# A change to a kernel

A Trainium2 kernel in Tile for eight cores. Each change is traced through the code before it is run; then its result is given, and at the end why.

## The inputs

From the reference program:

~~~python
D_MODEL = 1024
BATCH = 1
SEQ = 1024
DEPTH = 2
GRID_W = 64
CTX_LEN = 256
HEAD_DIM = 64
A_HEADS = (3 * D_MODEL) // (8 * HEAD_DIM)
A_WIDTH = A_HEADS * HEAD_DIM
B_WIDTH = D_MODEL // 4
HYENA_ORDER = 2
C_HEADS = (3 * D_MODEL) // (8 * HEAD_DIM)
C_KV_HEADS = 2
C_WIDTH = C_HEADS * HEAD_DIM
C_KV_WIDTH = C_KV_HEADS * HEAD_DIM
MIX_WIDTH = A_WIDTH + B_WIDTH + C_WIDTH
SPLIT_SIZES = (A_WIDTH, A_WIDTH, A_WIDTH, A_WIDTH, (HYENA_ORDER + 1) * B_WIDTH, B_WIDTH, C_WIDTH, C_KV_WIDTH, C_KV_WIDTH, C_WIDTH)
IN_WIDTH = 4 * A_WIDTH + (HYENA_ORDER + 2) * B_WIDTH + 2 * C_WIDTH + 2 * C_KV_WIDTH
NA_KH = 8
NA_KW = 16
WINDOW = 128
C_BLOCK = 128
ROPE_BASE = 10000.0
HY_EMB = 33
HY_BANDS = (HY_EMB - 1) // 2
HY_FILTER_WIDTH = 64
HY_SHORT = 3
HY_FAST_DECAY = 0.3
HY_SLOW_DECAY = 1.5
HY_TARGET = 1e-2
RMS_EPS = 1e-6
NEG_INF = -1e30
kernel_name = 'hybrid_natten_hyena_swa_prefix_block'
_drawn_inputs = setup_float32
def setup_float32(seed: int = 0) -> dict:
    key = jax.random.key(0)
    ks = jax.random.split(key, 22)
    f32 = jnp.float32
    def nrm(k, shape, s):
        return s * jax.random.normal(k, shape, f32)
    return {
        'x': nrm(ks[0], (BATCH, SEQ, D_MODEL), 1.0),
        'c': nrm(ks[1], (BATCH, D_MODEL), 1.0),
        'ctx': nrm(ks[2], (BATCH, CTX_LEN, D_MODEL), 1.0),
        'c_ctx': nrm(ks[3], (D_MODEL,), 1.0),
        'norm_g': 1.0 + nrm(ks[4], (DEPTH, D_MODEL), 0.02),
        'w_ada': nrm(ks[5], (DEPTH, D_MODEL, 3 * D_MODEL), 0.5 * D_MODEL ** -0.5),
        'b_ada': nrm(ks[6], (DEPTH, 3 * D_MODEL), 0.01),
        'w_in': nrm(ks[7], (DEPTH, D_MODEL, IN_WIDTH), D_MODEL ** -0.5),
        'w_out': nrm(ks[8], (DEPTH, MIX_WIDTH, D_MODEL), MIX_WIDTH ** -0.5),
        'na_rpb': nrm(ks[9], (DEPTH, A_HEADS, 2 * NA_KH - 1, 2 * NA_KW - 1), 0.1),
        'hy_conv_w': nrm(ks[10], (DEPTH, HY_SHORT, (HYENA_ORDER + 1) * B_WIDTH), HY_SHORT ** -0.5),
        'hy_conv_b': nrm(ks[11], (DEPTH, (HYENA_ORDER + 1) * B_WIDTH), 0.01),
        'hy_w1': nrm(ks[12], (DEPTH, HY_EMB, HY_FILTER_WIDTH), 1.0),
        'hy_b1': nrm(ks[13], (DEPTH, HY_FILTER_WIDTH), 0.1),
        'hy_freq1': 1.0 + nrm(ks[14], (DEPTH, HY_FILTER_WIDTH), 0.01),
        'hy_w2': nrm(ks[15], (DEPTH, HY_FILTER_WIDTH, HY_FILTER_WIDTH), HY_FILTER_WIDTH ** -0.5),
        'hy_b2': nrm(ks[16], (DEPTH, HY_FILTER_WIDTH), 0.1),
        'hy_freq2': 1.0 + nrm(ks[17], (DEPTH, HY_FILTER_WIDTH), 0.01),
        'hy_w3': nrm(ks[18], (DEPTH, HY_FILTER_WIDTH, 2 * HYENA_ORDER * B_WIDTH), HY_FILTER_WIDTH ** -0.5),
        'hy_d': nrm(ks[19], (DEPTH, HYENA_ORDER, B_WIDTH), 0.3),
        'sink': nrm(ks[20], (DEPTH, C_HEADS), 1.0),
        'final_g': 1.0 + nrm(ks[21], (D_MODEL,), 0.02),
    }
def setup_float32(seed=0):
    import zlib
    import numpy as np
    out = dict(_drawn_inputs(seed))
    spreads = {}
    factors = {'ctx': 3.101,
     'norm_g': 4.897,
     'b_ada': 3.219,
     'na_rpb': 53.8,
     'hy_conv_b': 5.076,
     'hy_freq1': 2.859,
     'hy_freq2': 8.0,
     'sink': 8.0,
     'final_g': 7.619}
    for name, (base, spread) in spreads.items():
        noise = np.random.default_rng([zlib.crc32(name.encode()), seed]).standard_normal(out[name].shape)
        drawn = base * np.exp(spread * noise) if base else spread * noise
        out[name] = jnp.asarray(drawn.astype(out[name].dtype))
    for name, factor in factors.items():
        out[name] = (out[name] * factor).astype(out[name].dtype)
    return out
def setup_inputs():
    return {k: jnp.asarray(v).astype(jnp.bfloat16) for k, v in setup_float32(0).items()}
~~~

## The kernel

This version passes the check below. Parts that the changes do not touch are left out, as marked.

~~~python
import math
import numpy as np
import concourse.bass as bass
from concourse import mybir
F16 = mybir.dt.float16
BF = mybir.dt.bfloat16
F32 = mybir.dt.float32
AF = mybir.ActivationFunctionType
OP = mybir.AluOpType
AX = mybir.AxisListType
G8 = [list(range(8))]
NEG = -30000.0
# ... lines 13 to 19 left out
def dft_tables(L):
    H, N = L // 2, 2 * L
# ... lines 22 to 49 left out
def filter_feats(L, n):
# ... lines 51 to 60 left out
    dec = np.exp(-t[:, None] * deltas[None, :])
# ... lines 62 to 67 left out
def rope_tables():
# ... lines 69 to 75 left out
    R = np.zeros((64, 64))
# ... lines 77 to 103 left out
def kernel(tc, ins, outs):
    nc = tc.nc
    pid = nc.partition_id()
    isH = pid // 6
    is7 = pid // 7
    why = "derived from a core index in 0..7"
    head = nc.s_assert_within(pid - isH - is7, 0, 5, skip_runtime_bounds_check_because=why)
    v, a, g, te, sy = nc.vector, nc.scalar, nc.gpsimd, nc.tensor, nc.sync
# ... lines 112 to 118 left out
    d_small = const(small_consts(), "c_small")
    d_conv, d_filt, d_wr = const(conv_np, "c_conv"), const(filt_np, "c_filt"), const(wr_np, "c_wr")
    d_convc, d_filtc, d_wrc = const(convc_np, "c_convc"), const(filtc_np, "c_filtc"), const(wrc_np, "c_wrc")
    d_z = const(np.concatenate([z_np[:, :512], zc_np[:, :128], z_np[:, 512:], zc_np[:, 128:]], 1), "c_z")
# ... lines 123 to 125 left out
    with tc.sbuf_pool(name="pers", bufs=1) as pool:
        T = lambda name, shape, dt: pool.tile(shape, dt, name=name)
        W = [T(f"W{l}", [128, 8, 512], BF) for l in range(2)]
        Wo_t = T("Wo", [128, 8, 1024], BF)
# ... lines 130 to 133 left out
        dec = T("dec", [128, 1280], F16)
        hft = T("hft", [128, 8704], F16)
        hftc = T("hftc", [128, 640], F16)
        s21 = T("s21", [128, 512], F16)
        wrt = [T("wr", [1, 640], F16), T("wrc", [1, 256], F16)]
        hw1 = T("w1", [66, 2, 64], BF)
        hw2 = T("w2", [128, 2, 64], BF)
        hw3 = [T(f"w3{l}", [128, 2, 2, 2, 16], BF) for l in range(2)]
        hdr = [T(f"dr{l}", [1, 2, 2, 16], BF) for l in range(2)]
        ksnd = T("ksnd", [128, 8, 704], F16)
        krcv = T("krcv", [128, 8, 704], F16)
        small = T("small", [128, 3, 128], F16)
        identb = T("identb", [128, 128], BF)
        ones_bf = T("ones_bf", [128, 128], BF)
        eps = T("eps", [128, 1], F32)
        vB = T("vB", [128, 72], F32)
        vC = T("vC", [128, 24], F32)
        vD = T("vD", [128, 8], F32)
        silc = T("silc", [128, 16], F16)
        wada_t = T("wada", [128, 8, 384], BF)
# ... lines 154 to 158 left out
        yT = T("yT", [128, 8, 172], F16)
        yall = T("yall", [128, 8, 172], F16)
        rpbr = T("rpbr", [30, 32], BF)
        rpbT = T("rpbT", [32, 30], F16)
        sink = T("sink", [1, 2], BF)
        one_rowb = T("one_rowb", [1, 128], BF)
# ... lines 165 to 182 left out
        def load_w(l, eng, js=(2, 3, 0, 1, 4, 5, 6, 7)):
            p3 = pid // 3
            att = [(0, pid), (2560, pid), (384, pid), (2944, p3), (768, pid), (3072, p3), (1152, pid), (3200, pid)]
            for j in js:
                base, mul = att[j]
                hb = 1536 + 256 * (j // 2) + 64 * (j % 2)
                at6 = base + 64 * (6 if mul is pid else 2)
                step7 = 64 if mul is pid else 0
                col = nc.s_assert_within(mul * 64 + isH * (hb - at6) + is7 * (128 - step7) + base, 0, 3520,
                                         skip_runtime_bounds_check_because=why)
                last = eng.dma_start(
                    out=W[l][:, :, j * 64:(j + 1) * 64],
                    in_=ins["w_in"][l][:, bass.ds(col, 64)].rearrange("(k p) n -> p k n", p=128),
                )
            return last
        def load_wo(l, eng):
            for (r0, src, n) in ((0, 0, 64), (64, 640, 64)):
                eng.dma_start(
                    out=Wo[l][r0:r0 + 64, 0:6, :],
                    in_=ins["w_out"][l][src:src + 384, :].rearrange("(s p) n -> p s n", p=64),
                )
            eng.dma_start(
                out=Wo[l][:, 6:8, :],
                in_=ins["w_out"][l][384:640, :].rearrange("(s p) n -> p s n", p=128),
            )
        def load_wada(l, eng):
            for k0 in (0, 4):
                eng.dma_start(
                    out=wada[l][:, k0:k0 + 4, :],
                    in_=ins["w_ada"][l, k0 * 128:(k0 + 4) * 128, :].rearrange("(k p) n -> p k n", p=128),
                )
# ... lines 214 to 230 left out
        def gather_h(hl, n0):
            with tc.collective(replica_groups=G8, shared_outs=[hbuf[0][:], hbuf[1][:]], sems=2) as cc:
                for h, o, n in ((0, 0, n0), (1, n0, 640)):
                    cc.remote_dma_broadcast_einops(hbuf[h][:, :, 0:n], hl[:, o:o + n], remote_sem=cc.sems[h], repeat="R p f -> S p R f")
                for h in range(2):
                    cc.wait_inc(cc.sems[h], 16, acquire=[hbuf[h][:]])
        pin = tc.keep_in_program_order
        def warm(pool_, n, tag):
            d = pool_.tile([128, 512], F32, name="warm", tag=tag)
            for _ in range(n):
                pin(te.matmul(d[:, 0:384], lhsT=ident, rhs=small[:].rearrange("p a b -> p (a b)"), start=True, stop=True))
        spm = {}
        for l, nm, nh in ((0, "m", 4), (0, "c", 1), (1, "m", 4)):
            spm[l, nm] = (T(f"PM{l}{nm}", [128, 2, 2, nh, 64], F16), T(f"rn{l}{nm}", [128, 2, 32], F32), T(f"dv{l}{nm}", [1, 64], F16))
        def mlp(sp, pm_, pp, zt, s2):
            fqs, s1 = [], []
            for l in range(2):
# ... lines 248 to 253 left out
                s1.append(sp.tile([128, 640], F16, name=f"s1{l}"))
            for q in range(2):
                for l in range(2):
                    w = 640 if l == 0 else 512
                    dst = (s1, s2)[q][l]
                    pq = pm_.tile([128, 1024], F32, name="mlp") if l == 0 else pp.tile([128, 512], F32, name="mlp1", tag="q1")
# ... lines 260 to 272 left out
        def time_filters(l, sp, psb, s2, dec, tags={}):
            if True:
                A = lambda name, shape, dt: sp.tile(shape, dt, name=name + str(l), tag=tags.get(name, name + str(l)), bufs=2 if tags.get(name) == "xsm" else 1)
                for L in (1024, 256)[:2 - l]:
                    H, nb = L // 2, L // 128
                    nh = nb // 2
                    nm = "m" if L == 1024 else "c"
# ... lines 280 to 320 left out
        def spectrum(l, psb):
            if True:
                for L in (1024, 256)[:2 - l]:
                    H, nb = L // 2, L // 128
                    nh = nb // 2
                    nm = "m" if L == 1024 else "c"
# ... lines 327 to 336 left out
                    for j0 in (8, 0, 16) if nh > 1 else (0,):
# ... lines 338 to 345 left out
                        v.tensor_mul(ksnd[:, 6:8, o0 + j0 * 32:o0 + (j0 + n) * 32].rearrange("p h (j c) -> p j h c", j=n),
                                     pk[:, 0:n].rearrange("p j (h c) -> p j h c", h=2), rn[:].unsqueeze(1).to_broadcast([128, n, 2, 32]))
                with tc.collective(replica_groups=G8, shared_outs=[krcv[:]], sems=1) as cc:
                    (recv,) = cc.sems
                    cc.remote_dma_broadcast_einops(krcv[:], ksnd[:], remote_sem=recv, rearrange="R p S f -> S p R f")
                    cc.wait_inc(recv, 16, acquire=[krcv[:]])
        class psy:
            dma_start = staticmethod(lambda **k: pin(sy.dma_start(**k)))
        kview = lambda o0, n: krcv[:, :, o0:o0 + n * 32].rearrange("p R (j o c) -> p o j R c", j=n, o=2)
        Km, Kc = kview(0, 17), kview(544, 5)
        def bias_table(l, pb, prp):
            if l == 0:
                te.transpose(prp[0:32, 0:30], rpbr[:], identb[0:30, 0:30])
                v.tensor_copy(rpbT[:], prp[0:32, 0:30])
            BT, BI = BTs[l], BIs[l]
# ... lines 361 to 368 stand in the diff
            g.memset(BI[64:128, 0, :], NEG)
        def tok(k, lo, n):
            return hall[k // 4][:, lo:lo + n, k % 4, 0:128]
        def ctx(k, lo, n):
            return hctx[:, k, lo:lo + n, :].rearrange("p r t -> p (r t)")
        def attention1(l, wp, psS, psM, nvg=0, tick=lambda: None):
            ctxq = l == 0
            Wl = W[l]
            pend = []
            if True:
                if l == 0:
                    g.memset(qA[64:128, :], 0.0)
                    g.memset(qC[0:64, :], 0.0)
                def flush():
# ... lines 383 to 395 left out
                segs = [(128, 0, lambda k: tok(k, 0, 4), 512), (128, 512, lambda k: tok(k, 4, 4), 512), (128, 1024, cx_, 256),
# ... lines 397 to 399 left out
                def mm(ps, sg, ks):
# ... lines 401 to 417 left out
                tiles = [psS.tile([128, 1024], F32, name="S", tag="S") for _ in range(2)]
                banks = [t[:, o:o + 512] for t in tiles for o in (0, 512)]
                for ps, sg in zip(banks, segs):
                    mm(ps, sg, range(4))
                for ps, sg in zip(banks, segs):
                    mm(ps, sg, range(4, 8))
                    flush()
                    evac(ps, sg)
                    tick()
                for sg in segs[4:]:
                    ps = psS.tile([128, 1024], F32, name="S", tag="S")
                    mm(ps, sg, range(8))
                    flush()
                    evac(ps, sg)
                    tick()
                flush()
# ... lines 434 to 439 stand in the diff
            ps = psM.tile([128, 512], F32, name="ps", tag="mm")
            n = 256 if (t < 8 or ctxq) else 128
            for k in range(8):
                lhsT = tok(k, t, 1).squeeze(1) if t < 8 else ctx(k, 4 * (t - 8), 4)
                te.matmul(ps[:, 0:n], lhsT=lhsT, rhs=Wl[:, k, 256:256 + n], start=(k == 0), stop=(k == 7))
            a.activation(V[:, t, :], ps[:, 0:128], AF.Copy)
            if n == 256:
                th = wp.tile([128, 128], F32, name="th")
                a.activation(th[:], ps[:, 128:256], AF.Tanh, scale=0.5)
                v.scalar_tensor_tensor(SG[:, t, :], th[:], 1.0, ps[:, 128:256], OP.add, OP.mult)
        def attention2(l, nvg=0):
            ctxq = l == 0
            with tc.sbuf_pool(name=f"at{l}", bufs=1) as ap_, tc.sbuf_pool(name=f"atw{l}", bufs=2) as wp, \
                    tc.psum_pool(name=f"aps{l}", bufs=2) as psS, tc.psum_pool(name=f"apm{l}", bufs=1) as psM, \
                    tc.psum_pool(name=f"apt{l}", bufs=2) as psT, tc.psum_pool(name=f"apo{l}", bufs=1) as psO:
                A = lambda name, shape, dt: ap_.tile(shape, dt, name=name + str(l))
                BT, BI = BTs[l], BIs[l]
                def s1(u):
                    q = (qA if u["pb"] == 0 else qC)[:, u["q0"]:u["q0"] + 128]
                    S = psS.tile([128, 1024], F32, name="S", tag="S")
# ... lines 460 to 468 left out
                    nm = wp.tile([128, 1], F32, name="nm", bufs=4)
# ... lines 470 to 490 left out
                def s3(u):
                    pb, blocks = u["pb"], u["blocks"]
                    if pb == 0:
                        ycur[0] = wp.tile([128, 128], F16, name="y", bufs=3)
                    y = ycur[0]
                    nb = len(blocks)
                    O = psO.tile([128, 64], F32, name="O")
                    for i, (vt, nr) in enumerate(blocks):
                        te.matmul(O[:], lhsT=u["PS"][0:nr, i, :], rhs=V[0:nr, vt, pb:pb + 64], start=(i == 0), stop=(i == nb - 1))
                    ri = wp.tile([128, 1], F32, name="ri", bufs=4)
                    v.reciprocal(ri[:], u["sm"][:])
                    v.scalar_tensor_tensor(y[:, pb:pb + 64], O[:], ri[:], SG[:, u["t"], pb:pb + 64], OP.mult, OP.mult)
                    if pb:
                        finish(y, u["dst"])
                cx = [(1024, 256, None, [(8, 128), (9, 128)])]
                def finish(y, dst):
                    py = psM.tile([128, 128], F16, name="py", tag="mm")
                    te.transpose(py[:], y[:], ident)
# ... lines 509 to 519 stand in the diff
                    nrows = k0b - k0 + 8
                    x0 = k0 - 2 * i + 7
                    B = BI if nrows == 9 else BT[:, x0:x0 + 8, :]
                    Bf = B.rearrange("p r c -> p (r c)")
                    segs = cx + [(k0 * 64, 256, Bf[:, 0:256], [(k0 // 2, 128), (k0 // 2 + 1, 128)])]
                    rest = [(k0 // 2 + 2, 128), (k0 // 2 + 3, 128)]
                    if nrows == 9:
                        rest.append((k0 // 2 + 4, 64))
                    segs.append((k0 * 64 + 256, nrows * 64 - 256, Bf[:, 256:nrows * 64], rest))
                    units.append(dict(pb=0, t=i, q0=i * 128, segs=segs))
                    segs = list(cx)
                    if i > 0:
                        segs.append(((i - 1) * 128, 128, small[:, 1, :], [(i - 1, 128)]))
                    segs.append((i * 128, 128, None, [(i, 128)]))
                    if i < 7:
# ... lines 535 to 545 stand in the diff
                    if l == 0 and n == 8:
# ... lines 547 to 554 stand in the diff
                    if 0 <= n - 2 < len(units):
                        s2(units[n - 2])
                    if 0 <= n - 3:
                        s3(units[n - 3])
        def hyena_sets(l, E):
            if True:
                A = lambda name, shape, dt: E["hp"].tile(shape, dt, name=name + str(l))
                def psb(shape, dt=F32):
                    return E["ps"].tile(shape, dt, name="b", tag="b")
                def conv_set(L, K_, tb, f, nstep):
                    nm = "m" if L == 1024 else "c"
                    H = L // 2
                    nh = H // 128
                    W_ = lambda n: E["wp"].tile([128, nh, 128], F16, name=f"{n}{nm}")
                    U, fold = {}, {}
                    rc = lambda ap: ap.rearrange("p f (R c) -> p f R c", c=16)
                    def mm(ps, c0, o, ks):
                        for k in ks:
                            te.matmul(ps[:, 0:nstep], lhsT=W[l][:, k, c0:c0 + 128], rhs=f(k, o), start=(k == 0), stop=(k == 7))
                    def proj(*t3s):
                        tl = [(t3, o, psb([128, 512])) for t3 in t3s for o in range(0, L, nstep)]
                        for t3, o, ps in tl:
                            mm(ps, t3 * 128, o, range(4))
                        for t3 in t3s:
                            proj2(t3, [(o, ps) for (tt, o, ps) in tl if tt == t3])
                    def proj2(t3, tl):
                        xs = E["wp"].tile([128, L + 2], F16, name=f"xs{nm}", tag=f"xs{nm}", bufs=2)
                        u = U[t3] = E["hp"].tile([128, L], F16, name=f"u{nm}{t3}", tag=f"u{nm}") if t3 < 2 else hU2[nm]
                        v.memset(xs[:, 0:1], 0.0)
                        v.memset(xs[:, L + 1:L + 2], 0.0)
                        for o, ps in tl:
# ... lines 586 to 600 stand in the diff
                        for par in range(2):
                            pt_ = psb([128, nh, 128], F16)
                            for b in range(nh):
                                te.transpose(pt_[:, b, :], e[:, par, b * 128:(b + 1) * 128], ident)
                            a.activation(ft_[:, par], pt_[:], AF.Copy, scale=1.0 / 32)
                            E.get("tick", lambda: None)()
                    def gate(o):
                        gx = U["g"] = hgx[nm]
                        ps = psb([128, 512])
                        for k in range(8):
                            te.matmul(ps[:, 0:nstep], lhsT=W[l][:, k, 384:512], rhs=f(k, o), start=(k == 0), stop=(k == 7))
                        a.activation(gx[:, o:o + nstep], ps[:, 0:nstep], AF.Silu)
                        v.tensor_mul(gx[:, o:o + nstep], gx[:, o:o + nstep], U[2][:, o:o + nstep])
                    def dft(o, vcur):
                        X, Y = [], []
# ... lines 616 to 620 left out
                            xx = E["wp"].tile([128, nh, 128], F16, name=f"X{ti}{nm}", tag=f"X{ti}{nm}")
# ... lines 622 to 654 left out
                            c_ = E["wp"].tile([128, nh, 128], F16, name=f"PQ{j}{nm}", tag=f"PQ{j}{nm}")
# ... lines 656 to 673 left out
                        Pc = E["wp"].tile([128, H], F32, name=f"Pc{nm}", tag=f"xs{nm}", bufs=2)
                        a.activation(Pc[:], pq[0][:, 0:H], AF.Copy)
                        lo = E["wp"].tile([128, H], F16, name=f"lo{nm}", tag=f"PQ0{nm}")
                        hi = E["wp"].tile([128, H], F16, name=f"hi{nm}", tag=f"PQ1{nm}")
# ... lines 678 to 689 left out
                    yield
                    y0 = dft(0, fold[0])
                    yield
                    gate(0)
                    yield
                    vn = idft_tok(y0)
                    yield
                    if L > nstep:
                        gate(nstep)
                    yield
                    y1 = dft(1, vn)
                    yield
                    idft_out(y1)
                    yield
# ... lines 704 to 709 stand in the diff
                if at and step in at:
                    at[step]()
        def hyena1(l, E, sets, at=None):
            steps(sets, "MCMMCC" if l == 0 else "MMM", at)
        def hyena2(l, E, sets):
# ... lines 715 to 722 stand in the diff
            hp, wp, ps = tc.sbuf_pool(name=f"hy{l}{part}", bufs=1), tc.sbuf_pool(name=f"hw{l}{part}", bufs=1), tc.psum_pool(name=f"hps{l}{part}", bufs=nb)
            return hp, wp, ps
        def part1(l, hsets, E):
            def ticker(sp, psp, tag):
                gen = time_filters(0, sp, lambda shape, dt=F32: psp.tile(shape, dt, name=tag, tag=tag), s20, dec)
                return gen, lambda *a_: next(gen, None)
            with tc.If(pid < 6) as cmp:
                with tc.sbuf_pool(name=f"aq{l}", bufs=2) as wp, tc.psum_pool(name=f"aqs{l}", bufs=2) as psS, tc.psum_pool(name=f"aqm{l}", bufs=2) as psM:
                    gen, tick = ticker(wp, psM, "tf")
                    attention1(l, wp, psS, psM, NVG, tick)
                    list(gen)
# ... lines 734 to 739 stand in the diff
                    list(gen)
                    E.pop("tick")
        def part2(l, hsets, E):
            with tc.If(pid < 6) as cmp:
                attention2(l, NVG)
            with cmp.Else():
                hp, wp, ps = arm_pools(l, 2)
                with hp as E["hp"], wp as E["wp"], ps as E["ps"]:
                    hyena2(l, E, hsets)
        NVG = 5
        arms = {}
        for l in range(2):
            E = {}
# ... lines 753 to 806 stand in the diff
                pv = pp.tile([128, 16], BF, name="pv", tag="s")
                te.transpose(pv[:], rowsA[:], identb[0:16, 0:16])
                pin(a.activation(ss[:, 2:4], ss[:, 0:2], AF.Sqrt, bias=eps[:], scale=1.0 / 1024))
                pin(a.activation(silc[:], pv[:], AF.Silu))
                v.reciprocal(ss[:, 4:6], ss[:, 2:4])
                v.tensor_scalar(xn[:], xl[:], ss[:, 4:5], None, OP.mult)
                v.tensor_scalar(cn[:], cl[:], ss[0:32, 5:6], None, OP.mult)
                pt = pp.tile([128, 8, 128], F16, name="pt")
                ptc = pp.tile([128, 8, 32], F16, name="ptc", tag="q1")
                for k in range(8):
                    te.transpose(pt[:, k, :], xn[:, k * 128:(k + 1) * 128], ident)
                for k in range(8):
                    te.transpose(ptc[:, k, :], cn[:, k * 128:(k + 1) * 128], small[0:32, 0, 0:32])
                pa = pp.tile([128, 8], F32, name="pa", tag="s")
                ada(0, pa, hlt[:, 640:652].unsqueeze(1))
# ... lines 822 to 845 left out
                for k in range(8):
# ... lines 847 to 850 left out
                    else:
                        v.tensor_scalar(hk[:, :, 0:128], hk[:, :, 0:128], M0[:, 8 + k:9 + k], M0[:, k:k + 1], OP.mult, OP.add)
                    g.tensor_scalar(hctx[:, k], hk[:, :, 128:160], M1[:, 8 + k:9 + k], M1[:, k:k + 1], OP.mult, OP.add)
                for c, n in ((4096, 2048), (6144, 2560), (0, 2048), (2048, 2048)):
                    psy.dma_start(out=hft[:, c:c + n], in_=d_filt[:, c:c + n])
                psy.dma_start(out=hftc[:], in_=d_filtc[:])
                psy.dma_start(out=wrt[0][:], in_=d_wr[:])
                psy.dma_start(out=wrt[1][:], in_=d_wrc[:])
                g.tensor_copy(role[0:1, 0:8192:2048], hft[0:1, 2048:2052])
                with tc.If(pid < 6) as cmp:
                    psy.dma_start(out=oh, in_=d_oh[:])
                with cmp.Else():
                    psy.dma_start(out=hconv[:, 0:4], in_=d_conv[:, 0:4])
                    psy.dma_start(out=hconv[:, 4:6], in_=d_conv[:, 4:6])
                    psy.dma_start(out=hconvc, in_=d_convc[:])
                for l in range(2):
# ... lines 867 to 875 stand in the diff
            with tc.psum_pool(name="wp0", bufs=1) as wpool:
                warm(wpool, 12, "w")
# ... lines 878 to 883 stand in the diff
                    pin(te.transpose(ptx[:, k, :], xl[:, k * 128:(k + 1) * 128], identb[:]))
                for k in range(8):
                    pin(te.transpose(ptcx[:, k, :], cl[:, k * 128:(k + 1) * 128], identb[0:32, 0:32]))
                a.activation(xT[:, :, 0:128], ptx[:], AF.Copy)
                a.activation(xT[:, :, 128:160], ptcx[:], AF.Copy)
        for l in range(2):
            E, hsets = arms[l]
            if l == 0:
                part2(l, hsets, E)
            else:
                with tc.If(pid < 6) as cmp:
                    with tc.sbuf_pool(name=f"aq{l}", bufs=2) as wp, tc.psum_pool(name=f"aqs{l}", bufs=2) as psS, tc.psum_pool(name=f"aqm{l}", bufs=2) as psM:
                        attention1(l, wp, psS, psM)
                    attention2(l)
# ... lines 898 to 911 stand in the diff
                sqb = TT("sqb", [128, 8, 160], BF)
# ... lines 913 to 921 stand in the diff
                    po = pp.tile([128, 160], F32, name="po")
                    for r in range(8):
                        te.matmul(po[:, 0:n], lhsT=Wo[l][:, r, m * 128:(m + 1) * 128], rhs=yall[:, r, 0:n], start=(r == 0), stop=(r == 7))
                    for vv, c0, c1 in rng:
                        v.scalar_tensor_tensor(xT[:, m, c0:c1], po[:, c0:c1], mod[l, vv][:, 16 + m:17 + m], xT[:, m, c0:c1], OP.mult, OP.add)
                    a.activation(sqb[:, m, 0:n], xT[:, m, 0:n], AF.Square)
                    for vv, c0, c1 in rng:
                        gcol = mod[1, vv][:, 8 + m:9 + m] if l == 0 else vB[:, 16 + m:17 + m]
                        g.tensor_scalar(xa[:, m, c0:c1], xT[:, m, c0:c1], gcol, 0.0, OP.mult, OP.add)
                for m in range(8):
                    te.matmul(pss[:, 0:n], lhsT=ones_bf[:], rhs=sqb[:, m, 0:n], start=(m == 0), stop=(m == 7))
                a.activation(lnv[:, 0:n], pss[:, 0:n], AF.Sqrt, bias=eps[:], scale=1.0 / 1024)
                v.reciprocal(rstd[:, 0:n], lnv[:, 0:n])
                if l == 0:
                    hlt = TT("hl", [128, 1280], F16)
                    hl = hlt[:].rearrange("p (k t) -> p k t", k=8)
                    xr = TT("xr", [128, 8, 160], F32)
                    for k in range(8):
                        v.tensor_mul(xr[:, k, :], xa[:, k, :], rstd[:])
                        for vv, c0, c1 in rng:
                            sh = mod[1, vv][:, k:k + 1]
                            if k % 2 == 0:
# ... lines 944 to 949 stand in the diff
                    g.tensor_copy(Wo_t[:, 0:8:6, 0], hall[1][:, 0, 3, 0:2])
                    load_wo(1, sy)
                    for k in range(8):
                        g.tensor_copy(hctx[:, k], hall[k // 4][:, :, k % 4, 128:160])
                else:
                    outT = TT("outT", [128, 8, 128], BF)
                    outM = TT("outM", [128, 1024], BF)
                    outG = TT("outG", [128, 8, 1024], BF)
                    pf = pp.tile([128, 8, 128], BF, name="pf", bufs=1)
                    for k in range(8):
                        v.tensor_mul(outT[:, k, :], xa[:, k, 0:128], rstd[:, 0:128])
                        te.transpose(pf[:, k, :], outT[:, k, :], identb[:])
                    v.tensor_copy(outM[:].rearrange("p (k c) -> p k c", k=8), pf[:])
                    with tc.collective(replica_groups=G8, shared_outs=[outG[:]], sems=1) as cc:
                        (recv,) = cc.sems
                        cc.remote_dma_broadcast_einops(outG[:], outM[:], remote_sem=recv, repeat="R p f -> S p R f")
                        cc.wait_inc(recv, 16, acquire=[outG[:]])
                    sy.dma_start(out=outs[0][0].rearrange("(r p) d -> p r d", p=128), in_=outG[:])
~~~

## The check

Each version is built for the chip and then run in the instruction-level simulator with its race detector on. The run must end, and the outputs must be finite and agree with the reference within bounds. A version can fail by a data race, a semaphore race, a deadlock, NaN or inf, wrong values, a read of memory that it has not written, or a refusal by the build. The simulator fills memory that was never written with NaN and refuses most reads of bytes that still belong to an earlier tile. Tile gives a tile its slot at its first write; tiles of one tag take their slots in the order in which the code first writes them, while other ready work may be reordered; a deadlock over slots is found when the kernel is built.

## Change 1, to the kernel above

~~~diff
--- before.py
+++ after.py
@@ -361,8 +361,8 @@
             for c in range(64):
                 te.matmul(pb[:, c, 0:15], lhsT=oh[:, c, :], rhs=rpbT[:, l * 15:(l + 1) * 15], start=True, stop=True)
             pbr = pb.rearrange("p c r -> p r c")
-            v.tensor_copy(BT[0:64, 0:15, :], pbr[0:64, 0:15, :])
-            v.tensor_copy(BT[64:128, 1:16, :], pbr[64:128, 0:15, :])
+            a.activation(BT[0:64, 0:15, :], pbr[0:64, 0:15, :], AF.Copy)
+            a.activation(BT[64:128, 1:16, :], pbr[64:128, 0:15, :], AF.Copy)
             g.tensor_copy(BI[0:64, 0:8, :], BT[0:64, 3:11, :])
             g.tensor_copy(BI[64:128, 1:9, :], BT[64:128, 4:12, :])
             g.memset(BI[0:64, 8, :], NEG)
@@ -434,6 +434,8 @@
                 for t in vgorder[:nvg]:
                     vgate(l, wp, psM, t)
                     tick()
+                if l == 0:
+                    bias_table(0, psS.tile([128, 64, 16], F32, name="pb", tag="S"), psM.tile([128, 128], BF, name="prp", tag="mm"))
         vgorder = [8, 9] + list(range(8))
         def vgate(l, wp, psM, t):
             ctxq, Wl = l == 0, W[l]
@@ -509,11 +511,6 @@
                     a.activation(dst, py[:].rearrange("p (s f) -> p s f", f=dst.shape[-1]) if len(dst.shape) == 3 else py[:], AF.Copy, scale=0.5)
                 units = []
                 ycur = [None]
-                if ctxq:
-                    for c in range(2):
-                        for pb in (0, 64):
-                            units.append(dict(pb=pb, t=8 + c, q0=1024 + 128 * c, dst=yT[:, 4 * c:4 * c + 4, 128:160],
-                                              segs=cx + ([(None, 1, None, [])] if pb else [])))
                 for i in range(8):
                     k0 = min(max(2 * i - 4, 0), 8)
                     k0b = min(max(2 * i + 1 - 4, 0), 8)
@@ -535,11 +532,14 @@
                         segs.append(((i + 1) * 128, 128, small[:, 2, :], [(i + 1, 128)]))
                     segs.append((None, 1, None, []))
                     units.append(dict(pb=64, t=i, q0=i * 128, segs=segs, dst=yT[:, i, 0:128]))
+                if ctxq:
+                    for c in range(2):
+                        for pb in (0, 64):
+                            units.append(dict(pb=pb, t=8 + c, q0=1024 + 128 * c, dst=yT[:, 4 * c:4 * c + 4, 128:160],
+                                              segs=cx + ([(None, 1, None, [])] if pb else [])))
                 vg = vgorder[nvg:]
                 def table(ll):
                     bias_table(ll, psS.tile([128, 64, 16], F32, name="pb", tag="S"), psM.tile([128, 128], BF, name="prp", tag="mm"))
-                if l == 0:
-                    table(0)
                 for n in range(len(units) + 3):
                     if n < len(units):
                         s1(units[n])
@@ -547,8 +547,6 @@
                         ada(1, psM.tile([128, 512], F32, name="pa", tag="mm"), yT[:, :, 160:172])
                     if l == 0 and n == 12:
                         table(1)
-                    if l == 0 and n == 15:
-                        list(time_filters(1, ap_, lambda shape, dt=F32: psM.tile(shape, dt, name="tf", tag="mm"), s21, dec))
                     for _ in range(1 + l):
                         if vg:
                             vgate(l, wp, psM, vg.pop(0))
@@ -586,15 +584,16 @@
                             mm(ps, t3 * 128, o, range(4, 8))
                             a.activation(xs[:, 1 + o:1 + o + nstep], ps[:, 0:nstep], AF.Copy)
                         E.get("tick", lambda: None)()
-                        cw = lambda tap: vC[:, l * 9 + tap * 3 + t3:l * 9 + tap * 3 + t3 + 1]
                         cb = vC[:, 18 + l * 3 + t3:19 + l * 3 + t3]
-                        v.tensor_scalar(u[:], xs[:, 1:L + 1], cw(1), cb, OP.mult, OP.add)
-                        v.scalar_tensor_tensor(u[:], xs[:, 0:L], cw(0), u[:], OP.mult, OP.add)
-                        v.scalar_tensor_tensor(u[:], xs[:, 2:L + 2], cw(2), u[:], OP.mult, OP.add)
+                        for o in range(0, L, nstep):
+                            ps = psb([128, 512])
+                            for tap in range(3):
+                                te.matmul(ps[:, 0:nstep], lhsT=E["dg"][:, tap * 3 + t3, :], rhs=xs[:, o + tap:o + tap + nstep], start=(tap == 0), stop=(tap == 2))
+                            a.activation(u[:, o:o + nstep], ps[:, 0:nstep], AF.Identity, bias=cb)
                         if t3 < 2:
                             e = fold[t3] = A(f"e{nm}{t3}", [128, 2, H], F16)
                             v.tensor_add(e[:, 0, :], u[:, 0:H], u[:, H:L][:, ::-1])
-                            (g if E.get("tick") else v).tensor_sub(e[:, 1, :], u[:, 0:H], u[:, H:L][:, ::-1])
+                            v.tensor_sub(e[:, 1, :], u[:, 0:H], u[:, H:L][:, ::-1])
                     def tokmajor(t3):
                         e = fold[t3]
                         ft_ = fold[t3] = hfold[nm, t3]
@@ -704,6 +703,10 @@
                 M = conv_set(1024, Km, hconv, lambda k, o: tok(k, o // 128, 4), 512)
                 C = conv_set(256, Kc, hconvc, lambda k, o: ctx(k, 0, 8), 256) if l == 0 else None
                 return M, C
+        def diags(l, E):
+            E["dg"] = E["hp"].tile([128, 9, 128], BF, name=f"dg{l}")
+            for j in range(9):
+                (v if j % 2 else g).tensor_scalar(E["dg"][:, j, :], identb[:], vC[:, l * 9 + j:l * 9 + j + 1], 0.0, OP.mult, OP.add)
         def steps(sets, order, at=None):
             for step, ch in enumerate(order):
                 next(sets[0] if ch == "M" else sets[1])
@@ -715,8 +718,6 @@
             at = {}
             if l == 0:
                 at[5] = lambda: ada(1, E["ps"].tile([128, 512], F32, name="b", tag="b"), yT[:, :, 160:172])
-                at[7] = lambda: list(time_filters(1, E["wp"], lambda shape, dt=F32: E["ps"].tile(shape, dt, name="b", tag="b"), s21, dec,
-                                             {"ht0m": "X0m", "ht1m": "X1m", "sq0m": "X2m", "sq1m": "X3m", "pmm": "xsm"}))
             steps(sets, "MCMCMCMCMCMC" if l == 0 else "M" * 6, at)
             warm(E["ps"], 20, "b")
         def arm_pools(l, part, nb=8):
@@ -734,6 +735,7 @@
             with cmp.Else():
                 hp, wp, ps = arm_pools(l, 1)
                 with hp as E["hp"], wp as E["wp"], ps as E["ps"]:
+                    diags(l, E)
                     gen, tick = ticker(E["wp"], E["ps"], "b")
                     E["tick"] = tick
                     hyena1(l, E, hsets)
@@ -753,54 +755,55 @@
             arms[l] = E, hyena_sets(l, E)
         with tc.sbuf_pool(name="pro", bufs=1) as pro:
             TP = lambda name, shape, dt: pro.tile(shape, dt, name=name)
-            xl = TP("xl", [128, 1024], BF)
-            ss = TP("ss", [128, 8], F32)
-            xn = TP("xn", [128, 1024], F16)
-            cn = TP("cn", [32, 1024], F16)
-            cl = TP("cl", [32, 1024], BF)
-            rowsA = TP("rowsA", [16, 128], BF)
-            rowsB = TP("rowsB", [72, 128], BF)
-            rowsC = TP("rowsC", [24, 128], BF)
-            rowsD = TP("rowsD", [8, 128], BF)
-            zt = TP("zt", [66, 1280], F16)
-            s20 = TP("s20", [128, 640], F16)
-            hlt = TP("hl0", [128, 1292], F16)
-            hl = [hlt[:, o:o + 640].rearrange("p (k t) -> p k t", k=4) for o in (0, 652)]
-            psy.dma_start(out=xl[:], in_=ins["x"][0])
-            psy.dma_start(out=cl[:], in_=ins["ctx"][0])
-            v.memset(rpbr[:], 1.0)
-            v.memset(ss[:], 1.0)
-            v.memset(eps[:], 1e-6)
-            v.memset(ones_bf[:], 1.0)
-            v.memset(one_rowb[:], 1.0)
-            v.memset(ksnd[:, 0:6].bitcast(F32), 0.0)
-            pin(a.dma_start(out=small[:], in_=d_small[:]))
-            pin(a.dma_start(out=rowsA[0:8, :], in_=ins["c"][0].rearrange("(k p) -> k p", p=128)))
-            pin(a.dma_start(out=rowsA[8:16, :], in_=ins["c_ctx"][:].rearrange("(k p) -> k p", p=128)))
-            pin(a.activation(ss[:, 7:8], eps[:], AF.Sqrt))
-            for k0 in (0, 4):
-                psy.dma_start(out=wada_t[:, k0:k0 + 4, :], in_=ins["w_ada"][0, k0 * 128:(k0 + 4) * 128, :].rearrange("(k p) n -> p k n", p=128))
-            psy.dma_start(out=zt[:], in_=d_z[:])
-            for i, nm in enumerate(("hy_b1", "hy_freq1", "hy_b2", "hy_freq2")):
-                psy.dma_start(out=rowsD[2 * i:2 * i + 2, 0:64], in_=ins[nm][:])
-            psy.dma_start(out=rowsB[0:16, :], in_=ins["norm_g"][:].rearrange("l (k p) -> (l k) p", p=128))
-            psy.dma_start(out=rowsB[16:24, :], in_=ins["final_g"][:].rearrange("(k p) -> k p", p=128))
-            psy.dma_start(out=rowsB[24:72, :], in_=ins["b_ada"][:].rearrange("l (k p) -> (l k) p", p=128))
-            load_w(0, psy, (2, 3, 0))
-            def load_w3(l, eng):
+            with tc.psum_pool(name="pp", bufs=1) as pp, tc.psum_pool(name="spm", bufs=1) as pm_, tc.sbuf_pool(name="mlp", bufs=1) as mp:
+                TM = lambda name, shape, dt: mp.tile(shape, dt, name=name)
+                xl = TP("xl", [128, 1024], BF)
+                ss = TP("ss", [128, 8], F32)
+                xn = TM("xn", [128, 1024], F16)
+                cn = TM("cn", [32, 1024], F16)
+                cl = TP("cl", [32, 1024], BF)
+                rowsA = TM("rowsA", [16, 128], BF)
+                rowsB = TM("rowsB", [72, 128], BF)
+                rowsC = TP("rowsC", [24, 128], BF)
+                rowsD = TM("rowsD", [8, 128], BF)
+                zt = TM("zt", [66, 1280], F16)
+                s20 = TP("s20", [128, 640], F16)
+                hlt = TM("hl0", [128, 1292], F16)
+                hl = [hlt[:, o:o + 640].rearrange("p (k t) -> p k t", k=4) for o in (0, 652)]
+                psy.dma_start(out=xl[:], in_=ins["x"][0])
+                psy.dma_start(out=cl[:], in_=ins["ctx"][0])
+                v.memset(rpbr[:], 1.0)
+                v.memset(ss[:], 1.0)
+                v.memset(eps[:], 1e-6)
+                v.memset(ones_bf[:], 1.0)
+                v.memset(one_rowb[:], 1.0)
+                v.memset(ksnd[:, 0:6].bitcast(F32), 0.0)
+                pin(a.dma_start(out=small[:], in_=d_small[:]))
+                pin(a.dma_start(out=rowsA[0:8, :], in_=ins["c"][0].rearrange("(k p) -> k p", p=128)))
+                pin(a.dma_start(out=rowsA[8:16, :], in_=ins["c_ctx"][:].rearrange("(k p) -> k p", p=128)))
+                pin(a.activation(ss[:, 7:8], eps[:], AF.Sqrt))
+                for k0 in (0, 4):
+                    psy.dma_start(out=wada_t[:, k0:k0 + 4, :], in_=ins["w_ada"][0, k0 * 128:(k0 + 4) * 128, :].rearrange("(k p) n -> p k n", p=128))
+                psy.dma_start(out=zt[:], in_=d_z[:])
+                for i, nm in enumerate(("hy_b1", "hy_freq1", "hy_b2", "hy_freq2")):
+                    psy.dma_start(out=rowsD[2 * i:2 * i + 2, 0:64], in_=ins[nm][:])
+                psy.dma_start(out=rowsB[0:16, :], in_=ins["norm_g"][:].rearrange("l (k p) -> (l k) p", p=128))
+                psy.dma_start(out=rowsB[16:24, :], in_=ins["final_g"][:].rearrange("(k p) -> k p", p=128))
+                psy.dma_start(out=rowsB[24:72, :], in_=ins["b_ada"][:].rearrange("l (k p) -> (l k) p", p=128))
+                load_w(0, psy, (2, 3, 0))
+                def load_w3(l, eng):
+                    for hh in range(2):
+                        eng.dma_start(out=hw3[l][hh * 64:hh * 64 + 64].rearrange("p d o h c -> p (d o h) c"),
+                                      in_=ins["hy_w3"][l].rearrange("p (q c) -> p q c", q=8)[:, :, bass.ds(pid * 16, 16)])
+                    eng.dma_start(out=hdr[l][:].rearrange("p o h c -> p (o h) c"),
+                                  in_=ins["hy_d"][l:l + 1].rearrange("l o (h c) -> l (o h) c", h=2)[:, :, bass.ds(pid * 16, 16)])
                 for hh in range(2):
-                    eng.dma_start(out=hw3[l][hh * 64:hh * 64 + 64].rearrange("p d o h c -> p (d o h) c"),
-                                  in_=ins["hy_w3"][l].rearrange("p (q c) -> p q c", q=8)[:, :, bass.ds(pid * 16, 16)])
-                eng.dma_start(out=hdr[l][:].rearrange("p o h c -> p (o h) c"),
-                              in_=ins["hy_d"][l:l + 1].rearrange("l o (h c) -> l (o h) c", h=2)[:, :, bass.ds(pid * 16, 16)])
-            for hh in range(2):
-                g.dma_start(out=hw1[hh * 33:hh * 33 + 33], in_=ins["hy_w1"][:].rearrange("l p c -> p l c"))
-            for hh in range(2):
-                g.dma_start(out=hw2[hh * 64:hh * 64 + 64], in_=ins["hy_w2"][:].rearrange("l p c -> p l c"))
-            load_w3(0, g)
-            g.dma_start(out=rowsC[0:18, :], in_=ins["hy_conv_w"][:].rearrange("l a (t c) -> (l a t) c", t=3)[:, bass.ds(is7 * 128, 128)])
-            g.dma_start(out=rowsC[18:24, :], in_=ins["hy_conv_b"][:].rearrange("l (t c) -> (l t) c", t=3)[:, bass.ds(is7 * 128, 128)])
-            with tc.psum_pool(name="pp", bufs=1) as pp, tc.psum_pool(name="spm", bufs=1) as pm_, tc.sbuf_pool(name="mlp", bufs=1) as mp:
+                    g.dma_start(out=hw1[hh * 33:hh * 33 + 33], in_=ins["hy_w1"][:].rearrange("l p c -> p l c"))
+                for hh in range(2):
+                    g.dma_start(out=hw2[hh * 64:hh * 64 + 64], in_=ins["hy_w2"][:].rearrange("l p c -> p l c"))
+                load_w3(0, g)
+                g.dma_start(out=rowsC[0:18, :], in_=ins["hy_conv_w"][:].rearrange("l a (t c) -> (l a t) c", t=3)[:, bass.ds(is7 * 128, 128)])
+                g.dma_start(out=rowsC[18:24, :], in_=ins["hy_conv_b"][:].rearrange("l (t c) -> (l t) c", t=3)[:, bass.ds(is7 * 128, 128)])
                 pin(a.activation(xn[:], xl[:], AF.Square, accum_out=ss[:, 0:1]))
                 v.scalar_tensor_tensor(cn[:], cl[:], 1.0, cl[:], OP.mult, OP.mult, accum_out=ss[0:32, 1:2])
                 pin(v.tensor_copy(identb[:], small[:, 0, :]))
@@ -867,9 +870,6 @@
                     psy.dma_start(out=rpbr[l * 15:(l + 1) * 15, 0:31], in_=ins["na_rpb"][l][bass.ds(head, 1)].rearrange("o r c -> (o r) c"))
                     psy.dma_start(out=sink[:, l:l + 1], in_=ins["sink"][l:l + 1, bass.ds(head, 1)])
                 load_w3(1, psy)
-                load_wo(0, psy)
-                load_w(1, psy)
-                load_wada(1, psy)
                 pvC = pp.tile([128, 72], BF, name="pvC", tag="s")
                 pin(te.transpose(pvC[:, 0:24], rowsC[:], identb[0:24, 0:24]))
                 v.tensor_copy(vC[:], pvC[:, 0:24])
@@ -878,6 +878,12 @@
             part1(0, arms[0][1], arms[0][0])
             with tc.psum_pool(name="sps0", bufs=3) as psp:
                 spectrum(0, lambda shape, dt=F32: psp.tile(shape, dt, name="b", tag="b"))
+                g.tensor_copy(Wo_t[0:1, 0:7:6, 0:1], ksnd[0:1, 7, 702:704].unsqueeze(2))
+                g.tensor_copy(W[1][0:1, 0, 0:512:64], ksnd[0:1, 7, 696:704])
+                g.tensor_copy(wada_t[0:1, 0:5:4, 0:1], ksnd[0:1, 7, 702:704].unsqueeze(2))
+                load_wo(0, psy)
+                load_w(1, psy)
+                load_wada(1, psy)
                 ptx = psp.tile([128, 8, 128], BF, name="ptx", tag="b")
                 ptcx = psp.tile([128, 8, 32], BF, name="ptcx", tag="b")
                 for k in range(8):
@@ -898,14 +904,11 @@
                 with cmp.Else():
                     hp, wp, ps = arm_pools(l, 0)
                     with hp as E["hp"], wp as E["wp"], ps as E["ps"]:
+                        diags(l, E)
                         hyena1(l, E, hsets)
                         hyena2(l, E, hsets)
             n = 160 if l == 0 else 128
             rng = [(0, 0, 128), (1, 128, 160)][:2 - l]
-            with tc.collective(replica_groups=G8, shared_outs=[yall[:]], sems=1) as cc:
-                (recv,) = cc.sems
-                cc.remote_dma_broadcast_einops(yall[:], yT[:], remote_sem=recv, rearrange="R p S f -> S p R f")
-                cc.wait_inc(recv, 16, acquire=[yall[:]])
             with tc.psum_pool(name=f"po{l}", bufs=4) as pp, tc.psum_pool(name=f"pq{l}", bufs=3) as psp, tc.sbuf_pool(name=f"tail{l}", bufs=1) as tp:
                 TT = lambda name, shape, dt: tp.tile(shape, dt, name=name)
                 xa = TT("xa", [128, 8, 160], F32)
@@ -913,9 +916,16 @@
                 lnv = TT("lnv", [128, 160], F32)
                 rstd = TT("rstd", [128, 160], F32)
                 psb = lambda shape, dt=F32: psp.tile(shape, dt, name="b", tag="b")
+                gen = time_filters(1, tp, psb, s21, dec) if l == 0 else None
+                for _ in range(4 if l == 0 else 0):
+                    next(gen)
+                warm(pp, 12, "po")
+                with tc.collective(replica_groups=G8, shared_outs=[yall[:]], sems=1) as cc:
+                    (recv,) = cc.sems
+                    cc.remote_dma_broadcast_einops(yall[:], yT[:], remote_sem=recv, rearrange="R p S f -> S p R f")
+                    cc.wait_inc(recv, 16, acquire=[yall[:]])
                 if l == 0:
                     modulation(1, yall[:, :, 160:172])
-                warm(pp, 12, "po")
                 pss = pp.tile([128, 160], F32, name="pss", bufs=1)
                 a.activation(lnv[:, 0:1], eps[:], AF.Sqrt)
                 for m in range(8):
@@ -944,6 +954,7 @@
                                 a.activation(hl[:, k, c0:c1], xr[:, k, c0:c1], AF.Identity, bias=sh)
                             else:
                                 (g if k % 4 == 1 else v).tensor_scalar(hl[:, k, c0:c1], xr[:, k, c0:c1], sh, 0.0, OP.add, OP.add)
+                    list(gen)
                     gather_h(hlt, 640)
                     spectrum(1, psb)
                     warm(psp, 16, "b")
~~~

### Trace

1. The hunks in order.
   - `bias_table`: the two copies PSUM to `BT` go from VectorE to ScalarE.
   - `attention1`: table 0 is built after the `vgate` loop, using tags "S" and "mm".
   - `attention2`: the four context units go from first to last; `table(0)` and `time_filters(1, ...)` leave.
   - `proj2`: the three-tap convolution becomes matmuls with `E["dg"]`, PSUM tag "b"; one subtraction goes from GpSimd to VectorE.
   - `diags` is new: [128, 9, 128] BF in `hp`, called in both arms that run `hyena1`. `hyena2` loses its filter call.
   - Prologue: `xn, cn, rowsA, rowsB, rowsD, zt, hlt` move from `pro` to `mp`, whose pools now open earlier.
   - `load_wo(0)`, `load_w(1)`, `load_wada(1)` move behind `spectrum(0)`, after three small GpSimd copies from `ksnd`.
   - Tail: `time_filters(1)` is split into four `next` calls and `list(gen)`; the warm-up and the `yall` collective move.

2. `bias_table` on ScalarE. `pbr[0:64, 0:15, :]` is [64, 15, 64], 960 elements per partition, read from PSUM with a step of 16 floats. ScalarE reads PSUM and writes SBUF, and its 960 elements lie far under the 4K limit. Column 15 of each group of 16 is never written by the matmuls (`pb[:, c, 0:15]`), and the slice stops before it. The destinations `BT[0:64, 0:15]` and `BT[64:128, 1:16]` are as before. The later GpSimd copies read `BT` in SBUF, not PSUM.

3. Does table 0 fit PSUM inside `attention1`? "S" is 1024 floats, 4 KiB, two banks, with 2 bufs: four banks. `psM` has "tf" and "mm", one bank each, 2 bufs: four banks. The new `pb` is 64*16*4 = 4096 bytes on "S", and `prp` is 256 bytes on "mm". The total stays eight. The earlier "S" tiles are freed by `evac`, and `prp` queues behind the `vgate` tiles, which their activations and `v.scalar_tensor_tensor` free. The remaining `list(gen)` uses "tf", so no slot cycle forms. Each one of the 64 matmuls has 15 columns inside one bank: 32 groups per bank.

4. Are the table's inputs ready that early? `rpbr` is filled by a DMA in the prologue, after its memset, and `oh` by `psy.dma_start(out=oh, ...)` under the same `pid < 6` condition. Both precede `part1` in program order. `table(1)` at n = 12 reads `rpbT`, written once by table 0 on the same cores. Where `BTs` and `oh` lie within larger tiles is left out, so aliasing with `attention1` data cannot be ruled on here.

5. Unit order at l = 0. `nvg` is 5, so tiles 8, 9, 0, 1, 2 of V exist from part 1 and `vg` is [3, 4, 5, 6, 7], one per trip. Unit 0 (i = 0, pb = 0) reaches `s3` at n = 3. It has k0 = 0, k0b = 0, nrows = 8, so its blocks are 8, 9, 0, 1, 2, 3. `V[:, 3]` is produced by the pop at n = 0. By n = 4 all tiles exist. The middle case i = 3 reaches `s3` at n = 9, when nothing is pending. The last units, 16 to 19, are the context ones; unit 19 reaches `s3` at n = 22, and the loop runs to n = 22. Context units read V 8 and 9 and write `yT[:, 4c:4c+4, 128:160]`, columns that `ada` (160:172) and the main units (0:128) do not touch. With pb alternating 0, 64, `ycur` still pairs properly. At l = 1 there are no context units in either version.

6. The convolution. The old form is xs[0:L]*w0 + xs[1:L+1]*w1 + xs[2:L+2]*w2 + cb. For o = 512, tap = 2, the new slice is 514:1026, inside L + 2 = 1026. The weight `dg[:, tap*3+t3]` comes from `vC[:, l*9+j]`, with j running 0 to 8: the same column. Multiplying the identity by `vC` puts w on the diagonal, and since `lhsT.T @ rhs` with a diagonal matrix scales rows, the sum agrees. `hy_conv_w` is bf16 at the input, so rounding to BF loses nothing. BF against F16 operands already meet in `lhsT=W[l]` with `hall`. Both ends of `xs` are memset, and the middle is evacuated by the ScalarE copy. start/stop form one group over one bank, read by `a.activation(u..., AF.Identity, bias=cb)`, `cb` being an fp32 [128, 1].

7. Can the extra "b" tiles deadlock? There are eight one-bank slots. Even a `proj` of all three t3 at L = 1024 holds six. The t3 = 0 pair is evacuated into `xs` before its convolution tiles are written, so further slots come free. `xs` has 2 bufs: the third waits for the first one's taps, which the PE issues earlier and which wait on nothing later. `u` shares one slot between t3 = 0 and 1; the second activation waits for the fold of the first, which is VectorE work on data already there. No cycle appears.

8. `diags`. `E["dg"]` is set before `hyena1` in both arms, and `proj2` looks it up when the generator runs. `identb` and `vC` are written in the prologue. GpSimd operands are SBUF only. The tile adds 9*128*2 = 2304 bytes to `hp`. At part 1 the move to `mp` frees `xn` 2048, `cn` 2048, `zt` 2560 and `hlt` 2584 from `pro`, more than is added. The l = 1 arm has `pro` closed. Is `dg` needed after part 1's pool closes? The orders give three steps per chain to `hyena1`, and the six further yields shown are dft and gate steps; the lines just before the first are left out, but the `tick` in `proj2` belongs to part 1 likewise.

9. Moved prologue tiles. Later readers of `pro` data outside `mp` are `xl` and `cl` (the pinned `ptx`, `ptcx` transposes) and `s20` (ticker); all three stay `TP`. `rowsC` also stays and is read inside. `zt`, `rowsA`, `rowsB`, `rowsD` feed prologue work. `hlt` feeds the first gather; the tail's own `hlt` is also a pool tile released after a gather, with releases depending on all accessors.

10. Delayed loads. `ksnd[0:1, 7, 696:704]`: does something write it? In `spectrum(0)` the 256 case starts at column 544 with five groups of 32, ending at 704, on rows 6:8. So columns 696:704 are written. Shapes: `Wo_t[0:1, 0:7:6, 0:1]` is [1, 2, 1] against [1, 2] unsqueezed; `W[1][0:1, 0, 0:512:64]` is [1, 8] against eight columns; `wada_t[0:1, 0:5:4, 0:1]` is [1, 2, 1]. Each touched element is later overwritten: `load_w` covers eight blocks of 64, `load_wo` rows 0:64 and 64:128 of 0:6 plus 6:8, `load_wada` both halves. Tile orders the writes after the copies. Consumers: `ada(1)` in part 2, `Wo[0]` in tail 0, `W[1]` in layer 1, all later.

11. The tail. `psp` has three one-bank slots; the same filters formerly ran through `psM`, one slot of "mm", so three suffice. PSUM: "po" 4, "pss" 1, "b" 3, eight. The filter's inputs `hw3[1]`, `hdr[1]`, `s21`, `dec` are persistent and loaded unconditionally, so all eight cores may run it outside the If. `list(gen)` precedes `spectrum(1, psb)`, which reads its products. Would four bare `next(gen)` calls exhaust the generator at l = 1, where only L = 1024 runs? The body with its yields is left out; nothing printed shows fewer than four.

12. The collectives keep their sequence: spectrum 0, `yall`, gather, spectrum 1. `modulation(1, yall...)` still follows the acquire, and the warm-up writes only its own "po" tile, which nobody reads.

13. No printed line yields a fault. The riskiest new access is `s3` of unit 0 reading `V[:, 3]` at n = 3, closed by `vgate(l, wp, psM, vg.pop(0))` at n = 0. What remains is the unseen yield count and the placement of `BTs`. The forecast is a pass.

Verdict before the run: it passes the check (chance of passing: 80 in 100).

### Result

The version passed the check.

## Why change 1 passed

A near version was refused by the build:

~~~text
ValueError: Not enough space for pool "hw01" with 13.625 kb per partition, max_allocated=0 in MemoryType.SB. There was 12.90625 kb per partition left
Pool allocated at kernel.py:826
~~~

From that version to this one:

~~~diff
--- before.py
+++ after.py
@@ -756,52 +756,53 @@
         with tc.sbuf_pool(name="pro", bufs=1) as pro:
             TP = lambda name, shape, dt: pro.tile(shape, dt, name=name)
-            xl = TP("xl", [128, 1024], BF)
-            ss = TP("ss", [128, 8], F32)
-            xn = TP("xn", [128, 1024], F16)
-            cn = TP("cn", [32, 1024], F16)
-            cl = TP("cl", [32, 1024], BF)
-            rowsA = TP("rowsA", [16, 128], BF)
-            rowsB = TP("rowsB", [72, 128], BF)
-            rowsC = TP("rowsC", [24, 128], BF)
-            rowsD = TP("rowsD", [8, 128], BF)
-            zt = TP("zt", [66, 1280], F16)
-            s20 = TP("s20", [128, 640], F16)
-            hlt = TP("hl0", [128, 1292], F16)
-            hl = [hlt[:, o:o + 640].rearrange("p (k t) -> p k t", k=4) for o in (0, 652)]
-            psy.dma_start(out=xl[:], in_=ins["x"][0])
-            psy.dma_start(out=cl[:], in_=ins["ctx"][0])
-            v.memset(rpbr[:], 1.0)
-            v.memset(ss[:], 1.0)
-            v.memset(eps[:], 1e-6)
-            v.memset(ones_bf[:], 1.0)
-            v.memset(one_rowb[:], 1.0)
-            v.memset(ksnd[:, 0:6].bitcast(F32), 0.0)
-            pin(a.dma_start(out=small[:], in_=d_small[:]))
-            pin(a.dma_start(out=rowsA[0:8, :], in_=ins["c"][0].rearrange("(k p) -> k p", p=128)))
-            pin(a.dma_start(out=rowsA[8:16, :], in_=ins["c_ctx"][:].rearrange("(k p) -> k p", p=128)))
-            pin(a.activation(ss[:, 7:8], eps[:], AF.Sqrt))
-            for k0 in (0, 4):
-                psy.dma_start(out=wada_t[:, k0:k0 + 4, :], in_=ins["w_ada"][0, k0 * 128:(k0 + 4) * 128, :].rearrange("(k p) n -> p k n", p=128))
-            psy.dma_start(out=zt[:], in_=d_z[:])
-            for i, nm in enumerate(("hy_b1", "hy_freq1", "hy_b2", "hy_freq2")):
-                psy.dma_start(out=rowsD[2 * i:2 * i + 2, 0:64], in_=ins[nm][:])
-            psy.dma_start(out=rowsB[0:16, :], in_=ins["norm_g"][:].rearrange("l (k p) -> (l k) p", p=128))
-            psy.dma_start(out=rowsB[16:24, :], in_=ins["final_g"][:].rearrange("(k p) -> k p", p=128))
-            psy.dma_start(out=rowsB[24:72, :], in_=ins["b_ada"][:].rearrange("l (k p) -> (l k) p", p=128))
-            load_w(0, psy, (2, 3, 0))
-            def load_w3(l, eng):
+            with tc.psum_pool(name="pp", bufs=1) as pp, tc.psum_pool(name="spm", bufs=1) as pm_, tc.sbuf_pool(name="mlp", bufs=1) as mp:
+                TM = lambda name, shape, dt: mp.tile(shape, dt, name=name)
+                xl = TP("xl", [128, 1024], BF)
+                ss = TP("ss", [128, 8], F32)
+                xn = TM("xn", [128, 1024], F16)
+                cn = TM("cn", [32, 1024], F16)
+                cl = TP("cl", [32, 1024], BF)
+                rowsA = TM("rowsA", [16, 128], BF)
+                rowsB = TM("rowsB", [72, 128], BF)
+                rowsC = TP("rowsC", [24, 128], BF)
+                rowsD = TM("rowsD", [8, 128], BF)
+                zt = TM("zt", [66, 1280], F16)
+                s20 = TP("s20", [128, 640], F16)
+                hlt = TM("hl0", [128, 1292], F16)
+                hl = [hlt[:, o:o + 640].rearrange("p (k t) -> p k t", k=4) for o in (0, 652)]
+                psy.dma_start(out=xl[:], in_=ins["x"][0])
+                psy.dma_start(out=cl[:], in_=ins["ctx"][0])
+                v.memset(rpbr[:], 1.0)
+                v.memset(ss[:], 1.0)
+                v.memset(eps[:], 1e-6)
+                v.memset(ones_bf[:], 1.0)
+                v.memset(one_rowb[:], 1.0)
+                v.memset(ksnd[:, 0:6].bitcast(F32), 0.0)
+                pin(a.dma_start(out=small[:], in_=d_small[:]))
+                pin(a.dma_start(out=rowsA[0:8, :], in_=ins["c"][0].rearrange("(k p) -> k p", p=128)))
+                pin(a.dma_start(out=rowsA[8:16, :], in_=ins["c_ctx"][:].rearrange("(k p) -> k p", p=128)))
+                pin(a.activation(ss[:, 7:8], eps[:], AF.Sqrt))
+                for k0 in (0, 4):
+                    psy.dma_start(out=wada_t[:, k0:k0 + 4, :], in_=ins["w_ada"][0, k0 * 128:(k0 + 4) * 128, :].rearrange("(k p) n -> p k n", p=128))
+                psy.dma_start(out=zt[:], in_=d_z[:])
+                for i, nm in enumerate(("hy_b1", "hy_freq1", "hy_b2", "hy_freq2")):
+                    psy.dma_start(out=rowsD[2 * i:2 * i + 2, 0:64], in_=ins[nm][:])
+                psy.dma_start(out=rowsB[0:16, :], in_=ins["norm_g"][:].rearrange("l (k p) -> (l k) p", p=128))
+                psy.dma_start(out=rowsB[16:24, :], in_=ins["final_g"][:].rearrange("(k p) -> k p", p=128))
+                psy.dma_start(out=rowsB[24:72, :], in_=ins["b_ada"][:].rearrange("l (k p) -> (l k) p", p=128))
+                load_w(0, psy, (2, 3, 0))
+                def load_w3(l, eng):
+                    for hh in range(2):
+                        eng.dma_start(out=hw3[l][hh * 64:hh * 64 + 64].rearrange("p d o h c -> p (d o h) c"),
+                                      in_=ins["hy_w3"][l].rearrange("p (q c) -> p q c", q=8)[:, :, bass.ds(pid * 16, 16)])
+                    eng.dma_start(out=hdr[l][:].rearrange("p o h c -> p (o h) c"),
+                                  in_=ins["hy_d"][l:l + 1].rearrange("l o (h c) -> l (o h) c", h=2)[:, :, bass.ds(pid * 16, 16)])
                 for hh in range(2):
-                    eng.dma_start(out=hw3[l][hh * 64:hh * 64 + 64].rearrange("p d o h c -> p (d o h) c"),
-                                  in_=ins["hy_w3"][l].rearrange("p (q c) -> p q c", q=8)[:, :, bass.ds(pid * 16, 16)])
-                eng.dma_start(out=hdr[l][:].rearrange("p o h c -> p (o h) c"),
-                              in_=ins["hy_d"][l:l + 1].rearrange("l o (h c) -> l (o h) c", h=2)[:, :, bass.ds(pid * 16, 16)])
-            for hh in range(2):
-                g.dma_start(out=hw1[hh * 33:hh * 33 + 33], in_=ins["hy_w1"][:].rearrange("l p c -> p l c"))
-            for hh in range(2):
-                g.dma_start(out=hw2[hh * 64:hh * 64 + 64], in_=ins["hy_w2"][:].rearrange("l p c -> p l c"))
-            load_w3(0, g)
-            g.dma_start(out=rowsC[0:18, :], in_=ins["hy_conv_w"][:].rearrange("l a (t c) -> (l a t) c", t=3)[:, bass.ds(is7 * 128, 128)])
-            g.dma_start(out=rowsC[18:24, :], in_=ins["hy_conv_b"][:].rearrange("l (t c) -> (l t) c", t=3)[:, bass.ds(is7 * 128, 128)])
-            with tc.psum_pool(name="pp", bufs=1) as pp, tc.psum_pool(name="spm", bufs=1) as pm_, tc.sbuf_pool(name="mlp", bufs=1) as mp:
+                    g.dma_start(out=hw1[hh * 33:hh * 33 + 33], in_=ins["hy_w1"][:].rearrange("l p c -> p l c"))
+                for hh in range(2):
+                    g.dma_start(out=hw2[hh * 64:hh * 64 + 64], in_=ins["hy_w2"][:].rearrange("l p c -> p l c"))
+                load_w3(0, g)
+                g.dma_start(out=rowsC[0:18, :], in_=ins["hy_conv_w"][:].rearrange("l a (t c) -> (l a t) c", t=3)[:, bass.ds(is7 * 128, 128)])
+                g.dma_start(out=rowsC[18:24, :], in_=ins["hy_conv_b"][:].rearrange("l (t c) -> (l t) c", t=3)[:, bass.ds(is7 * 128, 128)])
                 pin(a.activation(xn[:], xl[:], AF.Square, accum_out=ss[:, 0:1]))
                 v.scalar_tensor_tensor(cn[:], cl[:], 1.0, cl[:], OP.mult, OP.mult, accum_out=ss[0:32, 1:2])
~~~

The place that the near version shows to be tight is SBUF space in `part1`, and the line that keeps it right is the split of the prologue tiles: `TM = lambda name, shape, dt: mp.tile(shape, dt, name=name)`.

The near version kept all twelve tiles of the printed list in `pro`, which is still open when `part1(0, arms[0][1], arms[0][0])` runs. The name "hw01" comes from `name=f"hw{l}{part}"` with l = 0 and part = 1, so the refused pool is the work pool of that Hyena arm. It needed 13.625 KiB with 12.90625 left: 736 bytes short. The new `E["dg"]` takes 9 * 128 * 2 = 2304 bytes in `hp` of the same arm, more than the shortfall.

In this version `xn`, `cn`, `rowsA`, `rowsB`, `rowsD`, `zt` and `hl0` live in `mp`, which closes before `part1`. By their shapes they are 2048 + 2048 + 3 * 256 + 2560 + 2584 = 10008 bytes per partition. `cn`, `rowsA`, `rowsB`, `rowsD` and `zt` count in full, because the allocator reserves a tile's bytes on all 128 partitions. `mp` also stood inside `pro` before, so moving the tiles adds nothing to the prologue's own total.

What later code reads stays in `pro`: `xl` and `cl` for the `ptx` and `ptcx` transposes, and `s20` for the ticker. The rule comes from the message: a pool must fit in what is left.

On a chip. No chip run of this version is shown, and a pass in the simulator leaves that open.

The trace in hindsight. The forecast was right. Step 8 decided it: it set the 2304 bytes of `dg` against the tiles that leave `pro`. It listed four of the seven, 9240 bytes; all seven make 10008. Step 9 completes it, since the tiles read after `mp` closes keep their place. Step 13 put the greatest risk at `V[:, 3]`, while the near version broke on space, which step 8 had weighed without forming a total.



The pass settles the doubts left open in steps 4 and 11 for the simulator: where `BTs` and `oh` lie, and whether four `next(gen)` calls would exhaust the generator. Both rested on left-out lines, as did the columns of `spectrum(0)` in step 10, taken from `kview`.

To carry over. When a change adds a tile to a pool that opens while an outer pool is still open, count the outer pool's tiles that nothing reads any more, and check that each tile moved to a shorter-lived pool has its last reader inside it.
